# A change to a kernel

A Trainium2 kernel in raw Bass. Each change is traced through the code before it is run; then its result is given, and at the end why.

## The inputs

From the reference program:

~~~python
D_MODEL = 1024
BATCH = 1
SEQ = 512
DEPTH = 1
N_META = 16
POOL_WIDTH = D_MODEL // 2
POOL_WINDOWS = (2, 4, 8, 16)
POOL_GROUP = POOL_WIDTH // len(POOL_WINDOWS)
N_HEADS = 8
HEAD_DIM = 64
ATTN_WIDTH = N_HEADS * HEAD_DIM
Q_BLOCK = 128
RMS_EPS = 1e-6
IN_SIZES = (POOL_WIDTH, POOL_WIDTH, ATTN_WIDTH, ATTN_WIDTH, ATTN_WIDTH, ATTN_WIDTH, N_HEADS, D_MODEL, D_MODEL)
N_IN = 2 * POOL_WIDTH + 4 * ATTN_WIDTH + N_HEADS + 2 * D_MODEL
N_HEADS_2 = D_MODEL // HEAD_DIM
N_SB_HEADS = N_HEADS_2 // 2
N_CA_HEADS = N_HEADS_2 - N_SB_HEADS
D_SB = N_SB_HEADS * HEAD_DIM
D_CA = N_CA_HEADS * HEAD_DIM
D_IN = 3 * D_SB + 3 * D_CA
D_FF = 4 * D_MODEL
CHUNK = 64
LEFT_CHUNKS = 8
BAND = (LEFT_CHUNKS + 1) * CHUNK
REL_CLIP = 128
N_REL = 2 * REL_CLIP + 1
EPS = 1e-6
NEG_INF = -1e30
_drawn_inputs = setup_inputs
def setup_inputs(seed=0):
    out = dict(first_inputs(seed))
    for name, value in second_inputs(seed + 1).items():
        if name != "x":
            out[name + "_2"] = value
    return out
def setup_inputs(seed=0):
    import zlib
    import numpy as np
    out = dict(_drawn_inputs(seed))
    spreads = {}
    factors = {'meta_tokens': 3.465,
     'norm_g': 6.23,
     'final_norm_g': 2.872,
     'g_norm1_2': 8.0,
     'g_q_2': 8.0,
     'g_k_2': 8.0,
     'rel_bias_2': 8.0,
     'g_norm2_2': 8.0,
     'b_ada_2': 3.408}
    for name, (base, spread) in spreads.items():
        noise = np.random.default_rng([zlib.crc32(name.encode()), seed]).standard_normal(out[name].shape)
        drawn = base * np.exp(spread * noise) if base else spread * noise
        out[name] = __import__('jax').numpy.asarray(drawn.astype(out[name].dtype))
    for name, factor in factors.items():
        out[name] = (out[name] * factor).astype(out[name].dtype)
    return out
~~~

## The kernel

This version passes the check below. Parts that the changes do not touch are left out, as marked.

~~~python
from contextlib import ExitStack
import concourse.bass as bass
from concourse import mybir
F32 = mybir.dt.float32
F32R = mybir.dt.float32r
ALU = mybir.AluOpType
ACT = mybir.ActivationFunctionType
AX = mybir.AxisListType
D = 1024
SEQ = 512
META = 16
TOK = META + SEQ
# ... lines 13 to 28 left out
        for kh in range(2):
# ... lines 30 to 37 left out
        for kh in (1, 0):
# ... lines 39 to 46 left out
FG, CA, SB = range(8), range(8, 16), range(16, 24)
LAST_J = {h: -1 if h in FG else 0 for h in range(24)}
def n_score(h, i):
    return 4 * h + 4 - i
# ... lines 51 to 66 left out
AGE = dict(logits=1, max=2, exp=3, rcp=4, norm=5, sig=1, scan=3, weight=4, ph=1, pl=2, half=1, both=2, oh=3, ol=4,
# ... lines 68 to 72 left out
        for _ in range(n):
# ... lines 74 to 76 left out
def program(nc, x, xcols, wall, wf, poolw, params, fng, wada, crow_in, rel, out):
# ... lines 78 to 84 left out
    W_VCA, W_CA, W_VSB, W_SB, W_O, W_MLP = 28, 30, 34, 36, 40, 44
# ... lines 86 to 95 left out
    before = {W_OUT + 3: ("up", 16), W_VCA: ("up", 16), W_VCA + 1: over[W_OUT + 1], W_CA: over[W_OUT + 2],
              W_CA + 1: over[W_VCA + 1], W_MLP: ("value", n_turn(23, 0)), W_MLP + 2: over[W_O + 2]}
    for w_ in range(NH, NW):
        before.setdefault(w_, over[w_ - NH])
    with ExitStack() as ctx:
        def sb(name, shape, dt=F32, where=ctx):
            return where.enter_context(nc.sbuf_tensor(name, shape, dt))
        psum = ctx.enter_context(nc.psum_tensor("psum", [128, 8, 512], F32))
        bank = [psum[:, i, :] for i in range(8)]
# ... lines 105 to 129 left out
        mod = sb("mod", [128, 48])
# ... lines 131 to 134 left out
        c_ng, c_ps, c_g1, c_g2, c_gqk, c_bf, c_bada = (prm[:, 0:8], prm[:, 8:12], prm[:, 12:20], prm[:, 20:28],
# ... lines 136 to 163 left out
        x1 = sb("x1", [128, 4, D], where=w1)
# ... lines 165 to 167 left out
        ml = sb("ml", [128, 8, SEQ], F32R, where=w1a)
# ... lines 169 to 174 left out
        qk = sb("qk", [128, 2, 2, SEQ], where=b2a)
# ... lines 176 to 187 left out
        sq = two
        w2 = ExitStack()
        x2 = sb("x1b", [128, 4, D], where=w2)
        xn2 = sb("xnb", [128, 2, D], where=w2)
# ... lines 192 to 197 left out
        d = sems("dma_", "q0", "q1", "w0", "w1", "w2", "small", "wf", "pw", "c", "cb0", "cb1", "wa0", "wa1", "wa2", "wa3",
                 "crow",
                 "x0", "x1", "x2", "x3", "gf", "g0", "g1", "gt0", "gt1", "x4", "x5", "x6", "x7", "bt0", "bt1", "kd0", "kd1", "out")
        t = sems("pe_", "half", "ss0", "rb", "zh", "v", "f", "tpc", "za", "qz", "ku", "y", "g", "up", "out", "tp1",
                 "vca", "pq", "ss", "vsb", "o", "tp2", "w1", "w2", "score", "turn", "value")
        a = sems("act_", "wh", "sq0", "hh0", "rb", "hn", "wfh", "v", "f", "crow", "za", "qh", "kh", "z", "u", "zs", "yh", "g", "mh",
# ... lines 204 to 210 stand in the diff
            if w in (W_OUT + 3, W_VCA):
                i = 4 * (w - W_OUT - 3)
                return tuple(y[:, i:i + 4, :].rearrange("p a b -> p (a b)") for y in (ah, al))
            if w == W_MLP:
                return wx[:, 0, :], wx[:, 1, :]
            return wh[:, w % NH, :], wl[:, w % NH, :]
# ... lines 217 to 219 left out
        f_qk = {p: m for m, (kind, p) in enumerate(ORDER_1) if kind == "qk"}
        beats_f, first_f = beats_of(pieces_of(FG), [0] * 16 + [1] * 112 + [1, 2] * 16,
                                    lambda x: 0 if x is None else 16 * (f_qk[x[1] // 2] + 1) + 7)
        steps_s = 188
        beats_s, first_s = beats_of(
            pieces_of(CA) + pieces_of(SB), [1, 1, 1, 1, 2] * 22 + [1, 1] + [1, 2] * 24 + [2] * 7 + [4] * 5 + [1] * 16,
# ... lines 226 to 228 left out
        for x_ in beats_f + beats_s:
            if x_ and x_[0] == "T":
                n_ = n_turn(x_[1], x_[2])
                bk_ = (3, 6)[n_ % 2]
                turn_bank[n_] = (bk_, had[bk_])
                had[bk_] = n_
# ... lines 235 to 248 left out
        def off(h, i):
            m = META if h in FG else 0
            return sum(m + 128 * (j + 1) for j in range(i))
        PT = {0: 0, 1: 512, 2: 896, 3: 1152, -1: 1280}
        def head(h):
            if h in FG:
# ... lines 255 to 257 left out
        def block_p(h, i):
            m = META if h in FG else 0
            o = off(h, i)
            return head(h)[0][:, o:o + m + 128 * (i + 1)]
        def score_bank(h, i):
            return (4, 5, 4)[i] if h in FG else (5, 4, 5, 4)[i]
        def scores_at(h, i):
            m, n = META if h in FG else 0, 128 * (i + 1)
# ... lines 266 to 268 left out
        def small(h, i):
            c = 56 + 4 * (n_score(h, i) % 16)
            return sm[:, c:c + 1], sm[:, c + 1:c + 2], sm[:, c + 2:c + 3]
        def n_sb(h, i):
            return n_score(h, i) - 64
# ... lines 274 to 278 left out
            uppers[w_], lowers[w_] = {0: (0,), 1: (1,), 2: (2,), 3: (3,)}, {1: (0,), 2: (1,), 4: (2,), 5: (3,)}
        uppers[W_VSB + 1], lowers[W_VSB + 1] = {4: (0,), 5: (1,), 6: (2,), 7: (3,)}, {5: (0,), 6: (1,), 7: (2, 3)}
        uppers[W_O + 1], lowers[W_O + 1] = {3: (0,), 4: (1,), 5: (2,), 6: (3,)}, {4: (0,), 5: (1,), 6: (2,), 7: (3,)}
        def upper_at(w, s_):
            return uppers.get(w, UPPER).get(s_, ()) if w + 1 < NW else ()
        def lower_at(w, s_):
            return lowers.get(w, LOWER).get(s_, ()) if w + 1 < NW else ()
# ... lines 286 to 291 stand in the diff
                for part_ in range(2):
                    n_ = 16 * p_ + 8 * sub_ + part_
                    SB_UPPER.setdefault(n_ + 7, []).append((p_, sub_, part_))
                    SB_LOWER.setdefault(n_ + (9 if p_ == 3 and sub_ else 10), []).append((p_, sub_, part_))
        TURN_BANK_2 = ((1, 0), (4, 5))
        VSB_OUT = (79, 80, 91, 95)
        VSB_BANK, W_O_BANK = (0, 1, 2, 0), ((1, 0, 4, 5), (2, 3, 6, 7))
        def o_step(n):
            if n >= 184:
                return n - 184, 2
            m = (n - 160) % 12
            i, kt = (m // 4, 4 + m % 4) if m < 8 else ((m - 8) // 2, (m - 8) % 2)
            return 2 * ((n - 160) // 12) + i, kt
        def out_bank(h):
            return bank[2 if h in SB and h % 2 else 7]
# ... lines 307 to 329 left out
        def _(e):
# ... lines 331 to 344 left out
            def row_of_c(h):
                if h > 1:
                    e.wait_ge(v["score"], n_score(h - 2, 0))
                e.dma_start(cb[:, h % 2, :], crows[h:h + 1, :].to_broadcast([128, TOK])).then_inc(d[f"cb{h % 2}"], 16)
            def twice(p):
                _, _, *keys = stacks(p)
                for i, k in enumerate(keys):
                    if i < 2:
                        e.wait_ge(a["kh"], 2 * p + i + 1)
                    else:
                        e.wait_ge(v["kl"], 2 * p + i - 1)
# ... lines 356 to 371 left out
            for i in range(4):
                e.dma_start(x1[:, i, :], x[128 * i:128 * i + 128, :]).then_inc(d[f"x{i}"], 16)
            e.dma_start(gf[:, :], fng.to_broadcast([128, D])).then_inc(d["gf"], 16)
            loads_to(W_OUT + 3 + NR)
            for i in range(4):
                e.wait_ge(a["xk"], i + 1)
                e.dma_start(kept[i], x1[:, i, :]).then_inc(d[f"x{4 + i}"], 16)
            def table(h):
                if h > 9:
                    e.wait_ge(v["score"], n_score(h - 2, 0))
# ... lines 382 to 398 left out
            for i in range(4):
                e.wait_ge(d[f"x{4 + i}"], 32)
                e.dma_start(x2[:, i, :], kept[i]).then_inc(d[f"x{i}"], 16)
            loads_to(len(units))
        @block.scalar
        def _(e):
# ... lines 405 to 417 left out
            def first_unit(c, n, done):
                part = slice(512 * c, 512 * (c + n))
                e.dma_start(raw[:, 0, part], wall[0][:, part]).then_inc(d[done], 16)
            def h_raw(kt):
                e.wait_ge(d[f"x{kt}"], 16)
                if kt == 0:
                    e.wait_ge(d["small"], 16)
                e.activation(hh[:, kt, 0:TOK], xt[:, kt, :], ACT.Copy, scale=c_ng[:, kt:kt + 1]).then_inc(a["hh0"], 1)
# ... lines 426 to 429 left out
            def h_first(kt):
# ... lines 431 to 435 left out
                e.activation(hh[:, kt, 0:TOK], xt[:, kt, :], ACT.Copy, scale=c_ng[:, kt:kt + 1]).then_inc(a["hn"], 1)
            def values(i):
# ... lines 438 to 441 left out
                e.activation(v2[0:r, i, :, 0:64], bank[i if i < 4 else 7][0:r, :].rearrange("p (h c) -> p h c", h=8),
                             ACT.Copy, scale=sm[0:r, 48 + i:49 + i]).then_inc(a["v"], 1)
            e.dma_start(prm[:, :], params).then_inc(d["small"], 16)
# ... lines 445 to 481 left out
            e.activation(fe[:, :], fe[:, :], ACT.Exp, scale=-1.0).then_inc(a["f"], 1)
            e.wait_ge(a["f"], 2)
            e.activation(fe[:, :], fe[:, :], ACT.Ln, bias=1.0).then_inc(a["f"], 1)
# ... lines 485 to 498 left out
            def queries(p, src, scale, parts=(0, 1)):
                upper = stacks(p)
                if p > 1 and 0 in parts:
                    e.wait_ge(t["score"], 8 * p - 8)
                for i in parts:
                    e.activation(upper[i][64 * i:64 * i + 64, :], src[64 * i:64 * i + 64, :], ACT.Copy,
                                 scale=scale).then_inc(a["qh"], 1)
            def keys(p, src, parts=(0, 1)):
                _, _, *upper = stacks(p)
                for i in parts:
                    dst = upper[i][64 * i:64 * i + 64, :]
                    if p < 4:
                        dst = dst.rearrange("p (a b) -> p a b", a=2)
# ... lines 512 to 519 stand in the diff
                e.activation(block_p(h, i), block_p(h, i), ACT.Copy, scale=mx).then_inc(a["norm"], 1)
            def sigmoids(h, i):
                n = 128 * (i + 1)
                gg = gb[n_score(h, i) % 2]
                e.wait_ge(t["score"], n_score(h, i))
                e.wait_ge(t["turn"], n_turn(h - 2, 0))
                e.activation(block_p(h, i), scores_at(h, i), ACT.Sigmoid).then_inc(a["sig"], 1)
# ... lines 527 to 530 left out
                e.activation(gg[:, 512 - n:512], scores_at(h, i), ACT.Sigmoid, scale=-1.0).then_inc(a["sig1"], 1)
            def turned(h, j):
                _, ph, _, _, _ = head(h)
                rows, w_ = (128 if j >= 0 else META), 512 - 128 * max(j, 0)
                bk, _ = turn_bank[n_turn(h, j)]
                e.wait_ge(t["turn"], n_turn(h, j))
                if h == 8:
                    e.wait_ge(v["xn1"], 4)
                elif h > 0:
# ... lines 540 to 546 left out
            def out_upper(h):
                y = head(h)[4]
                if h in FG:
                    e.wait_ge(v["oz"], h // 2 + 1)
                else:
                    e.wait_ge(v["o"], h + 1)
                    e.wait_ge(t["vca"], 4)
                e.activation(ah[:, y, :], tmp[:, 1, :], ACT.Copy).then_inc(a["oh"], 1)
            def beat(flat, b_):
                def at(age):
                    return flat[b_ - age] if b_ >= age else None
                if (x_ := at(AGE["norm"])) and x_[0] == "S" and x_[1] not in SB:
                    normalize(*x_[1:])
                if ends(x_ := at(AGE["oh_fg"])) and x_[1] in FG and x_[1] % 2:
                    out_upper(x_[1])
                if ends(x_ := at(AGE["oh"])) and x_[1] not in FG and x_[1] % 2:
                    out_upper(x_[1])
                if (x_ := at(AGE["exp"])) and x_[0] == "S" and x_[1] not in SB:
                    exp(*x_[1:])
                if (x_ := at(AGE["sig"])) and x_[0] == "S" and x_[1] in SB:
                    sigmoids(*x_[1:])
                if (x_ := at(AGE["ph"])) and x_[0] == "T":
                    turned(*x_[1:])
                if ends(x_ := at(AGE["half"])):
                    half_out(x_[1])
            def pool_gate(p, part):
                if part == 0:
                    e.wait_ge(v["y"], p + 1)
                    e.activation(z_raw[p], z_raw[p], ACT.Sigmoid).then_inc(a["zs"], 1)
                else:
                    e.wait_ge(v["yz"], p + 1)
                    e.wait_ge(t["score"], n_score(7, 0))
# ... lines 579 to 648 left out
            def squares(i, part):
                n = 2 * i + part
                if part == 0:
                    e.wait_ge(v["x1"], 4 + i + 1)
                else:
                    e.wait_ge(v["yk"], i + 1)
                e.wait_ge(a["n1"], n) if n else e.wait_ge(v["tile"], 40)
                e.activation(products, scaled[:, i % 2, :] if part else x1[:, i, :], ACT.Square, scale=1.0 / 32,
                             accum_out=sm[:, 120 + n:121 + n]).then_inc(a["n1"], 1)
            def keep(i):
                e.wait_ge(g["rs1"], 3 * i + 3)
                e.activation(x1[:, i, :], scaled[:, i % 2, :], ACT.Copy, scale=sm[:, 128 + 2 * i:129 + 2 * i]).then_inc(a["xk"], 1)
            def h_upper(i, b):
                e.wait_ge(v["t1"], 2 * i + b + 1)
# ... lines 663 to 666 left out
            def vca(i):
                e.wait_ge(t["vca"], i + 1)
                e.activation(v_ca[:, i, :, 0:64], bank[VCA_BANK[i]].rearrange("p (h c) -> p h c", h=8),
                             ACT.Copy).then_inc(a["vca"], 1)
# ... lines 671 to 693 left out
            vca(0)
# ... lines 695 to 697 left out
            vca(1)
            h_upper(3, 0)
            h_upper(3, 1)
            upper(W_CA, 2)
            vca(2)
            upper(W_CA, 3)
            vca(3)
            e.preload_act_table_set("natural_log_exp_and_others")
# ... lines 706 to 722 stand in the diff
                        e.wait_ge(v["qn"], 2 * p - 7)
# ... lines 724 to 730 stand in the diff
                for b_ in range(first_s[n], first_s[n + 1]):
                    beat(beats_s, b_)
                if n < 64 and k % 8 == 7:
# ... lines 734 to 740 stand in the diff
                elif n in VSB_OUT:
                    i = VSB_OUT.index(n)
                    e.wait_ge(t["vsb"], i + 1)
                    if i == 0:
                        e.wait_ge(v["kl"], 16)
                    e.activation(v_sb[:, i, :, 0:64], bank[VSB_BANK[i]].rearrange("p (h c) -> p h c", h=8),
                                 ACT.Copy).then_inc(a["vsb"], 1)
                if 96 <= n < 176 and n - 96 in SB_UPPER:
                    for p, sub, part in SB_UPPER[n - 96]:
                        e.wait_ge(t["pq"], 8 + 2 * p + sub + 1)
                        if sub:
                            keys(8 + p, bank[0], (part,))
                        else:
                            if p == 1:
                                e.wait_ge(t["value"], n_turn(15, 0))
                            queries(8 + p, bank[1], 0.125, (part,))
            for b_ in range(first_s[steps_s], end_s):
                beat(beats_s, b_)
            def squares_2(ch, i):
                n = 4 * ch + i
                e.wait_ge(v["x2"], 2 * n + 2)
                e.wait_ge(a["n3"], n) if n else e.wait_ge(t["value"], n_turn(23, 0))
                e.activation(junk_2, x2[:, i, 512 * ch:512 * ch + 512], ACT.Square, scale=1.0 / 32,
                             accum_out=sm[:, 136 + n:137 + n]).then_inc(a["n3"], 1)
            def h_upper_2(i, b):
                e.wait_ge(v["t2"], 2 * i + b + 1)
# ... lines 767 to 794 left out
            def relu_sq(n):
# ... lines 796 to 798 left out
                else:
                    e.wait_ge(v["hl2"], 8)
# ... lines 801 to 806 left out
            for q in range(4):
# ... lines 808 to 821 left out
                for m in range(4):
                    w = W_MLP + 8 * q + 4 + m
                    for s_ in range(8):
                        slot(w, s_)
                        if q == 3 and m % 2 and s_ % 2:
                            ch, i = m // 2, s_ // 2
                            e.wait_ge(v["x3"], 2 * (24 + 4 * ch + i) + 2)
                            e.dma_start(out[128 * i:128 * i + 128, 512 * ch:512 * ch + 512],
                                        x2[:, i, 512 * ch:512 * ch + 512]).then_inc(d["out"], 16)
            e.wait_ge(d["out"], 16 * 8)
        @block.vector
        def _(e):
# ... lines 834 to 838 left out
            def sum_up(m):
# ... lines 840 to 842 left out
                if m == 40:
                    e.wait_ge(t["score"], n_score(23, 0))
                e.tensor_tensor_reduce(out=products, in0=src, in1=crow, scale=1.0, scalar=0.0, op0=ALU.mult,
                                       op1=ALU.add, accum_out=sm[:, m:m + 1]).then_inc(v["tile"], 1)
                if m in (23, 39, 47):
                    lo = {23: 0, 39: 24, 47: 40}[m]
                    e.wait_ge(v["tile"], m + 1)
                    e.tensor_tensor(mod[:, lo:m + 1], sm[:, lo:m + 1], c_bada[:, lo:m + 1], ALU.add).then_inc(v["mod"], 1)
                if m in (23, 39):
                    s_ = m // 24
                    e.wait_ge(v["mod"], s_ + 1)
                    e.scalar_tensor_tensor(cols[:, s_, :], mod[:, 24 * s_ + 8:24 * s_ + 16], 1.0, (c_g1, c_g2)[s_],
                                           ALU.add, ALU.mult).then_inc(v["ada"], 1)
# ... lines 856 to 860 left out
            def h_lower_raw(kt):
                e.wait_ge(a["hh0"], kt + 1)
                e.scalar_tensor_tensor(hl[:, kt, 0:TOK], xt[:, kt, :], c_ng[:, kt:kt + 1], hh[:, kt, 0:TOK].bitcast(F32),
                                       ALU.mult, ALU.subtract).then_inc(v["hl0"], 1)
            def normed_first(kt):
                e.wait_ge(a["rb"], 1)
                e.tensor_tensor(xt[:, kt, :], xt[:, kt, :], rs[:, :], ALU.mult).then_inc(v["xn0"], 1)
            def h_lower_first(kt):
                e.wait_ge(a["hn"], kt + 1)
                e.scalar_tensor_tensor(hl[:, kt, 0:TOK], xt[:, kt, :], c_ng[:, kt:kt + 1], hh[:, kt, 0:TOK].bitcast(F32),
                                       ALU.mult, ALU.subtract).then_inc(v["hn"], 1)
# ... lines 872 to 878 left out
            def add_squares(kt):
# ... lines 880 to 882 left out
                e.tensor_tensor(acc[:, :], sqs[:, 0, :] if kt == 1 else acc[:, :], sqs[:, kt % 2, :],
                                ALU.add).then_inc(v["acc"], 1)
# ... lines 885 to 902 left out
            e.tensor_scalar(sm[0:META, 52:53], bank[4][0:META, 8:9], 1.0 / D, EPS, ALU.mult,
                            ALU.add).then_inc(v["ss0"], 1)
            e.wait_ge(g["rs0"], 2)
            for i in range(4):
                e.tensor_scalar(dg[:, i, :], ident[:, :], sm[:, 48 + i:49 + i], None, ALU.mult).then_inc(v["dg"], 1)
            e.tensor_scalar(dg[0:META, 4, 0:META], ident[0:META, 0:META], sm[0:META, 52:53], None,
                            ALU.mult).then_inc(v["dg"], 1)
# ... lines 910 to 918 left out
            e.tensor_tensor(fa[:, 0:META], bank[6][:, 0:META], rs[:, 0:META], ALU.mult).then_inc(v["f"], 1)
            e.tensor_tensor(fa[:, META:TOK], bank[5], rs[:, META:TOK], ALU.mult).then_inc(v["f"], 1)
            e.wait_ge(v["f"], 2)
            e.tensor_scalar(fa[:, :], fa[:, :], c_bf, None, ALU.add).then_inc(v["f"], 1)
# ... lines 923 to 927 left out
            e.tensor_tensor_scan(fc[:, :], ones[:, 0:1].to_broadcast([128, TOK]), fa[:, :], 0.0, ALU.mult, ALU.add).then_inc(v["scan"], 1)
            def gate(n):
                e.wait_ge(t["za"], n + 1)
                e.tensor_tensor(za[:, n, :], bank[n % 2], rs[:, META:TOK], ALU.mult).then_inc(v["za"], 1)
            def silu(n):
                e.wait_ge(a["za"], n + 1)
                e.tensor_tensor(za[:, n, :], tmp[:, n % 2, :], za[:, n, :], ALU.mult).then_inc(v["za"], 1)
# ... lines 935 to 956 left out
            def queries(p, src, scale, parts=(0, 1)):
                both = stacks(p)
                for i in parts:
                    rows, other = slice(64 * i, 64 * i + 64), slice(64 - 64 * i, 128 - 64 * i)
                    e.wait_ge(a["qh"], 2 * p + i + 1)
                    e.scalar_tensor_tensor(both[i][other, :], src[rows, :], scale, both[i][rows, :].bitcast(F32),
                                           ALU.mult, ALU.subtract).then_inc(v["ql"], 1)
            def keys(p, src, parts=(0, 1)):
                _, _, *both = stacks(p)
                for i in parts:
                    rows = slice(64 * i, 64 * i + 64)
                    dst, upper_ = both[2 + i][rows, :], both[i][rows, :].bitcast(F32)
                    if p < 4:
                        dst, upper_ = (x_.rearrange("p (a b) -> p a b", a=2) for x_ in (dst, upper_))
                    e.wait_ge(a["kh"], 2 * p + i + 1)
# ... lines 972 to 978 stand in the diff
                        e.wait_ge(d[f"cb{h % 2}"], 16 * (h // 2 + 1))
                        if h > 1:
                            e.wait_ge(t["turn"], n_turn(h - 2, -1))
                        elif h == 0:
                            e.wait_ge(v["cc"], 1)
                            e.wait_ge(t["f"], 2)
                    e.scalar_tensor_tensor(block_p(h, i), scores_at(h, i), ccol[:, i, h:h + 1],
                                           cb[:, h % 2, 0:META + n], ALU.add, ALU.subtract).then_inc(v["score"], 1)
                else:
                    if i == 3:
                        e.wait_ge(g["bt"], h - 7)
# ... lines 990 to 1005 stand in the diff
                e.reciprocal(mx, su).then_inc(v["rcp"], 1)
            def sticks(h, i):
                n = 128 * (i + 1)
                gg = gb[n_score(h, i) % 2][:, 512 - n:512]
                e.wait_ge(g["mask1"], 2 * n_sb(h, i))
                e.tensor_tensor_scan(gg[:, ::-1], gg[:, ::-1], ones[:, 0:1].to_broadcast([128, n]), 1.0, ALU.mult,
                                     ALU.mult).then_inc(v["scan_s"], 1)
            def stick_weights(h, i):
# ... lines 1014 to 1017 left out
                e.tensor_tensor(block_p(h, i), block_p(h, i), gb[n_score(h, i) % 2][:, 513 - n:513],
                                ALU.mult).then_inc(v["pw"], 1)
            def turned(h, j):
                _, ph, pl, _, _ = head(h)
                rows, w_ = (128 if j >= 0 else META), 512 - 128 * max(j, 0)
                bk, _ = turn_bank[n_turn(h, j)]
# ... lines 1024 to 1027 left out
            def both_out(h):
# ... lines 1029 to 1032 left out
                e.tensor_tensor(tmp[par:par + 64, 1, :], out_bank(h)[0:64, :], tmp[0:64, 0, :],
                                ALU.add).then_inc(v["o"], 1)
            def out_gate(h):
                e.wait_ge(v["o"], h + 1)
                e.tensor_tensor(tmp[:, 1, :], tmp[:, 1, :], za[:, h // 2, :], ALU.mult).then_inc(v["oz"], 1)
# ... lines 1038 to 1042 left out
            def beat(flat, b_):
                def at(age):
                    return flat[b_ - age] if b_ >= age else None
                if ends(x_ := at(AGE["ol_fg"])) and x_[1] in FG and x_[1] % 2:
                    out_lower(x_[1])
                if ends(x_ := at(AGE["ol"])) and x_[1] not in FG and x_[1] % 2:
                    out_lower(x_[1])
                if (x_ := at(AGE["weight"])) and x_[0] == "S" and x_[1] in SB:
                    stick_weights(*x_[1:])
                if (x_ := at(AGE["rcp"])) and x_[0] == "S" and x_[1] not in SB:
                    inverse_sum(*x_[1:])
                if (x_ := at(AGE["scan"])) and x_[0] == "S" and x_[1] in SB:
# ... lines 1055 to 1061 stand in the diff
                if ends(x_ := at(AGE["both"])):
                    both_out(x_[1])
                if (x_ := at(AGE["logits"])) and x_[0] == "S" and x_[1] not in SB:
                    logits(*x_[1:])
            def pool_sums(p, s_):
                n = p * (p + 3) // 2
# ... lines 1068 to 1075 left out
                if s_ <= p:
                    e.tensor_tensor(us[s_ % 2][:, lo:TOK], src[:, lo:TOK], src[:, lo - dd:TOK - dd],
                                    ALU.add).then_inc(v["u"], 1)
                else:
                    e.scalar_tensor_tensor(us[(p + 1) % 2][:, META:TOK], us[p % 2][:, META:TOK], 1.0 / (2 << p),
                                           ub[:, META:TOK], ALU.mult, ALU.subtract).then_inc(v["u"], 1)
            def pool_out(p):
                e.wait_ge(t["y"], p + 1)
                e.scalar_tensor_tensor(y_raw[p], bank[2 if p == 3 else 0], c_ps[:, p:p + 1], z_raw[p], ALU.mult,
                                       ALU.mult).then_inc(v["y"], 1)
            def pool_gate(p, part):
                if part == 0:
                    e.wait_ge(a["zs"], p + 1)
                    e.tensor_tensor(y_raw[p], y_raw[p], z_raw[p], ALU.mult).then_inc(v["yz"], 1)
# ... lines 1090 to 1092 left out
            for n in range(steps_f):
# ... lines 1094 to 1096 left out
                if k == 9 and n < 128 and ORDER_1[n // 16][0] == "qk":
                    queries(ORDER_1[n // 16][1], bank[0], 0.125)
                if k == 1 and 16 <= n < 144 and ORDER_1[n // 16 - 1][0] == "qk":
# ... lines 1100 to 1116 left out
            e.tensor_tensor(crow, crow, products, ALU.mult).then_inc(v["crow"], 1)
            def merge(ee, i):
# ... lines 1119 to 1121 left out
                if i % 2 == 0:
                    if n:
                        e.wait_ge(a["mh"], n)
                        e.wait_ge(v["ml"], n)
                    else:
                        e.wait_ge(v["yl"], 4)
                e.tensor_tensor(two[:, i % 2, :], bank[up_bank(ee, i)], sg[:, i, :], ALU.mult).then_inc(v["m"], 1)
                if i % 2:
                    e.wait_ge(v["m"], 3 * n + 2)
                    e.tensor_tensor(two[:, 0, :], two[:, 0, :], two[:, 1, :], ALU.add).then_inc(v["m"], 1)
            def merge_lower(n):
                e.wait_ge(a["mh"], n + 1)
                e.tensor_tensor(ml[:, n, :], two[:, 0, :], mh[:, n, :].bitcast(F32), ALU.subtract).then_inc(v["ml"], 1)
# ... lines 1135 to 1148 left out
            def residual_1(ch, i):
# ... lines 1150 to 1153 left out
                e.tensor_tensor(o, bank[OUT_BANK[ch][i]], o, ALU.add).then_inc(v["x1"], 1)
# ... lines 1155 to 1162 left out
            def scale(i):
                if i > 1:
                    e.wait_ge(a["xk"], i - 1)
                    e.wait_ge(v["xn1"], i - 1)
# ... lines 1167 to 1169 left out
                e.wait_ge(v["x1"], 4 + i + 1)
                e.tensor_tensor(scaled[:, i % 2, :], x1[:, i, :], gf[:, :], ALU.mult).then_inc(v["yk"], 1)
            def norms(i):
                e.wait_ge(g["rs1"], 3 * i + 3)
                e.wait_ge(t["tp1"], i) if i else e.wait_ge(v["ol"], 4)
                e.tensor_scalar(normed, scaled[:, i % 2, :], sm[:, 129 + 2 * i:130 + 2 * i], None,
                                ALU.mult).then_inc(v["xn1"], 1)
            def h_mod(i, b):
                e.wait_ge(t["tp1"], i + 1)
                if i:
                    e.wait_ge(v["hl1"], 2 * i + b - 1)
                elif b == 0:
                    e.wait_ge(v["ada"], 1)
                    e.wait_ge(v["ml"], 8)
                for k in range(4):
                    kt = 4 * b + k
                    ins = e.tensor_scalar(two[:, b, 128 * k:128 * k + 128], bank[TURN_BANK[i % 2][b]][:, 128 * k:128 * k + 128],
                                          cols[:, 0, kt:kt + 1], mod[:, kt:kt + 1], ALU.mult, ALU.add)
                ins.then_inc(v["t1"], 1)
            def h_lower(i, b):
                e.wait_ge(a["hh1"], 2 * i + b + 1)
                part = (slice(None), slice(4 * b, 4 * b + 4), slice(META + 128 * i, META + 128 * i + 128))
                e.tensor_tensor(hl[part], two[:, b, :].rearrange("p (k c) -> p k c", k=4), hh[part].bitcast(F32),
                                ALU.subtract).then_inc(v["hl1"], 1)
            def vca(i):
                e.wait_ge(a["vca"], i + 1)
                e.tensor_tensor(v_ca[:, i, :, 64:128], bank[VCA_BANK[i]].rearrange("p (h c) -> p h c", h=8),
                                v_ca[:, i, :, 0:64].bitcast(F32), ALU.subtract).then_inc(v["vca"], 1)
# ... lines 1198 to 1200 left out
            scale(0)
# ... lines 1202 to 1205 left out
            scale(1)
# ... lines 1207 to 1209 left out
            scale(2)
# ... lines 1211 to 1216 left out
            scale(3)
# ... lines 1218 to 1224 left out
            vca(0)
# ... lines 1226 to 1230 left out
            vca(1)
# ... lines 1232 to 1234 left out
            h_lower(3, 1)
            lower(W_CA, 2)
            vca(2)
            lower(W_CA, 3)
            vca(3)
            for n in range(steps_s):
# ... lines 1241 to 1256 stand in the diff
                    if sub:
                        keys(8 + p, bank[0], (part,))
                    else:
# ... lines 1260 to 1277 stand in the diff
                                    v_sb[:, i, :, 0:64].bitcast(F32), ALU.subtract).then_inc(v["vsb"], 1)
            for b_ in range(first_s[steps_s], end_s):
                beat(beats_s, b_)
            def add_gated(j, bk, ready, n, ch, i, sem):
                o = x2[:, i, 512 * ch:512 * ch + 512]
                dst = tmp[:, n % 2, :]
# ... lines 1284 to 1287 left out
                elif n == 0:
# ... lines 1289 to 1293 left out
                e.tensor_tensor(dst, bank[bk], gt[:, j, 512 * ch:512 * ch + 512], ALU.mult).then_inc(sem, 1)
                e.wait_ge(sem, 2 * n + 1)
                e.tensor_tensor(o, o, dst, ALU.add).then_inc(sem, 1)
            def norm_2(i):
# ... lines 1298 to 1300 left out
                e.tensor_scalar(xn2[:, i % 2, :], x2[:, i, :], sm[:, 144 + i:145 + i], None,
                                ALU.mult).then_inc(v["xn2"], 1)
            def h_mod_2(i, b):
                e.wait_ge(t["tp2"], i + 1)
                if i:
                    e.wait_ge(v["hl2"], 2 * i + b - 1)
                elif b == 0:
                    e.wait_ge(v["ada"], 2)
                    e.wait_ge(v["qn"], 8)
                for k in range(4):
                    kt = 4 * b + k
                    ins = e.tensor_scalar(two[:, b, 128 * k:128 * k + 128],
                                          bank[TURN_BANK_2[i % 2][b]][:, 128 * k:128 * k + 128],
                                          cols[:, 1, kt:kt + 1], mod[:, 24 + kt:25 + kt], ALU.mult, ALU.add)
                ins.then_inc(v["t2"], 1)
            def h_lower_2(i, b):
                e.wait_ge(a["hh2"], 2 * i + b + 1)
                part = (slice(None), slice(4 * b, 4 * b + 4), slice(META + 128 * i, META + 128 * i + 128))
                e.tensor_tensor(hl[part], two[:, b, :].rearrange("p (k c) -> p k c", k=4), hh[part].bitcast(F32),
                                ALU.subtract).then_inc(v["hl2"], 1)
            def out_sum(ch, i):
                add_gated(0, W_O_BANK[ch][i], t["o"], 4 * ch + i, ch, i, v["x2"])
# ... lines 1323 to 1362 left out
            def square(n):
# ... lines 1364 to 1366 left out
                else:
                    e.wait_ge(v["score"], 64)
                e.scalar_tensor_tensor(s2[n % 2], bank[w1_bank(n)], 0.0, two[:, n % 2, :], ALU.max,
                                       ALU.mult).then_inc(v["r2"], 1)
# ... lines 1371 to 1397 left out
        def _(e):
# ... lines 1399 to 1413 left out
            def mask_fg(h, i):
                p = block_p(h, i)
                n = p.shape[1]
                e.wait_ge(v["score"], n_score(h, i))
                e.affine_select(out=p[:, n - 128:n], in_=p[:, n - 128:n], compare_op=ALU.is_ge, fill=NEG, base=0,
                                pattern=[[-1, 128]], channel_multiplier=1).then_inc(g["mask"], 1)
# ... lines 1420 to 1428 left out
            def gate_rows(s_):
                e.wait_ge(v["mod"], 2 * s_ + 1)
# ... lines 1431 to 1447 left out
            def load_tile(m):
                if m in range(4, 40) or m > 43:
                    e.wait_ge(v["tile"], m - 3)
                dst, loaded, _ = tile_of(m)
# ... lines 1452 to 1454 left out
            for i in range(4):
# ... lines 1456 to 1458 left out
                e.tensor_scalar(r[:, 0:1], m1, EPS, None, ALU.add).then_inc(g["rs1"], 1)
                e.wait_ge(a["n1"], 2 * i + 2)
                e.wait_ge(g["rs1"], 3 * i + 1)
                e.tensor_scalar(r[:, 1:2], r[:, 0:1], EPS, m2, ALU.mult, ALU.add).then_inc(g["rs1"], 1)
# ... lines 1463 to 1489 left out
        def _(e):
# ... lines 1491 to 1576 left out
            def score(h, i):
# ... lines 1578 to 1625 left out
            def value(h, j):
                _, ph, pl, vals, _ = head(h)
                i0, rows, w_ = max(j, 0), (128 if j >= 0 else META), 512 - 128 * max(j, 0)
                lhs = vals[0:rows, j if j >= 0 else 4, :]
                if j == 3:
                    if h == 0:
                        e.wait_ge(v["v"], 5)
                    elif h == 8:
                        e.wait_ge(v["vca"], 4)
                    elif h == 16:
                        e.wait_ge(v["vsb"], 4)
                    if h == 17:
                        e.wait_ge(v["vsb"], 3)
# ... lines 1639 to 1650 left out
            def product(p):
# ... lines 1652 to 1656 left out
                else:
                    m = [kind for kind in ORDER_1].index(("uz", p)) + 1
                    e.wait_ge(*((a["z"], ORDER_1[m][1] + 1) if ORDER_1[m][0] == "uz" else (v["ql"], 2 * ORDER_1[m][1] + 2)))
                e.matmul(bank[2 if p == 3 else 0], pw[:, 128 * p:128 * p + 128], us[(p + 1) % 2][:, META:TOK],
                         start=True, stop=True).then_inc(t["y"], 1)
            for m in range(8):
                w = W_1 + m
                for k in range(16):
                    n = 16 * m + k
                    if k == 0:
# ... lines 1667 to 1671 left out
                        else:
                            e.wait_ge(v["ql"], 2 * ORDER_1[m - 1][1] + 2)
                        if m > 1 and ORDER_1[m - 2][0] == "uz":
                            e.wait_ge(v["y"], ORDER_1[m - 2][1] + 1)
                    if k == 8:
# ... lines 1677 to 1681 left out
                        else:
                            e.wait_ge(v["kl"], 2 * ORDER_1[m - 1][1] + 2)
# ... lines 1684 to 1745 left out
            for kh in range(2):
                w = W_OUT + kh
                for i in range(4):
                    if kh == 0 and i == 0:
                        e.wait_ge(v["m"], 22)
                    if kh == 0 and i == 3:
                        e.wait_ge(v["turn"], n_turn(7, -1))
                    for k in range(4):
                        if i == 0:
                            e.wait_ge(v["wl"], 4 * w + k + 1)
                            e.wait_ge(v["ml"], 4 * kh + k + 1)
                        ins = by_rows(w, k, 4 * kh + k, bank[OUT_BANK[0][i]], (mh, ml), 128 * i, 128,
                                      kh == 0 and k == 0, kh == 1 and k == 3)
                    if kh:
                        ins.then_inc(t["out"], 1)
                if kh == 0:
                    ins.then_inc(t["half"], 1)
            def out_block(i):
                if i == 0:
                    e.wait_ge(v["m"], 24)
                for kt in range(8):
# ... lines 1767 to 1769 left out
                    ins = by_rows(w, kt % 4, kt, bank[OUT_BANK[1][i]], (mh, ml), 128 * i, 128, kt == 0, kt == 7)
                ins.then_inc(t["out"], 1)
            def turn_block(i):
                e.wait_ge(v["xn1"], i + 1)
                if i < 2:
                    e.wait_ge(v["x1"], 2 * i + 2)
                else:
                    e.wait_ge(v["t1"], 2 * i - 2)
# ... lines 1778 to 1781 left out
            def vca_block(i):
                for kt in range(8):
# ... lines 1784 to 1786 left out
                    if kt % 4 == 0:
                        e.wait_ge(v["hl1"], 2 * i + kt // 4 + 1)
                    ins = by_rows(w, kt % 4, kt, bank[VCA_BANK[i]], (hh, hl), META + 128 * i, 128, kt == 0, kt == 7)
                ins.then_inc(t["vca"], 1)
# ... lines 1791 to 1799 left out
            turn_block(3)
            vca_block(2)
            vca_block(3)
            for n in range(steps_s):
                w, k = W_CA + n // 16, n % 16
                if n < 64:
# ... lines 1806 to 1813 stand in the diff
                    if k % 8 == 7:
                        ins.then_inc(t["pq"], 1)
                elif n < 96:
# ... lines 1817 to 1823 stand in the diff
                    if i == 3 and kt == 3:
                        ins.then_inc(t["half"], 1)
                    if kt == 7:
                        ins.then_inc(t["vsb"], 1)
                elif n < 160:
                    p, sub = (n - 96) // 16, k // 8
                    if k % 8 == 0:
                        if p:
                            e.wait_ge(v["kl"] if sub else v["ql"], 16 + 2 * p)
                        else:
                            e.wait_ge(v["vsb"], 4 if sub else 2)
# ... lines 1835 to 1837 left out
                else:
                    i, kt = o_step(n)
                    w = W_O + (kt < 4)
                    if kt == 4:
                        e.wait_ge(*((v["ql"], 24), (v["kl"], 24), (a["sig1"], 32), (a["sig1"], 32))[i])
                    if i == 0:
                        e.wait_ge(v["wl"], 4 * w + kt % 4 + 1)
                        e.wait_ge(v["ol"], 8 if kt > 3 else 9 + kt)
# ... lines 1846 to 1853 stand in the diff
                    else:
                        e.wait_ge(v["vca"], 3)
                    e.matmul(bank[2], blk[:, :], sq[:, sub, :], start=True, stop=True).then_inc(t["ss"], 1)
                for b_ in range(first_s[n], first_s[n + 1]):
                    beat(beats_s[b_])
            for b_ in range(first_s[steps_s], end_s):
# ... lines 1860 to 1864 left out
            def turn_2(i):
                e.wait_ge(v["xn2"], i + 1)
                if i > 1:
                    e.wait_ge(v["t2"], 2 * i - 2)
                for kt in range(8):
                    ins = e.transpose(bank[TURN_BANK_2[i % 2][kt // 4]][:, 128 * (kt % 4):128 * (kt % 4) + 128],
                                      xn2[:, i % 2, 128 * kt:128 * kt + 128], ident[:, :])
# ... lines 1872 to 1891 left out
            def hidden(sub, c0, n):
                for k in range(8):
                    if c0 == 0 and sub == 1 and k == 2:
                        turn_2(3)
                    if c0 == 0 and k % 4 == 0:
                        e.wait_ge(v["hl2"], 5 + k // 4)
                    elif k % 4 == 0:
                        e.wait_ge(v["hl2"], 7 + k // 4)
# ... lines 1900 to 1906 left out
            for q in range(4):
# ... lines 1908 to 1918 left out
                for m in range(4):
                    w, ch, kh = W_MLP + 8 * q + 4 + m, m // 2, m % 2
                    for i in range(4):
                        for k in range(4):
                            if i == 0:
                                e.wait_ge(v["wl"], 4 * w + k + 1)
                                if ch == 0:
                                    e.wait_ge(v["sl"], 8 * q + 4 * kh + k + 1)
# ... lines 1927 to 1979 left out
~~~

## The check

Each version is built for the chip and then run in the instruction-level simulator with its race detector on. The run must end, and the outputs must be finite and agree with the reference within bounds. A version can fail by a data race, a semaphore race, a deadlock, NaN or inf, wrong values, a read of memory that it has not written, or a refusal by the build. The simulator fills memory that was never written with NaN and refuses most reads of bytes that still belong to an earlier tile.

## Change 1, to the kernel above

~~~diff
--- before.py
+++ after.py
@@ -204,7 +204,7 @@
                  "n1", "xk", "hh1", "vca", "sq", "ln", "sq_s", "vsb", "n3", "hh2", "r", "sh",
                  "exp", "norm", "sig", "sig1", "turn", "o", "oh")
         v = sems("dve_", "wl", "acc", "ss0", "dg", "xn0", "hl0", "hn", "wfl", "v", "f", "scan", "crow", "cc", "za", "u", "y", "yz", "yl", "m",
-                 "ml", "tile", "mod", "ada", "x1", "yk", "xn1", "t1", "hl1", "vca", "q", "qn", "ql", "kl", "vsb", "x2", "xn2", "t2", "hl2",
+                 "ml", "tile", "mod", "ada", "x1", "yk", "xn1", "t1", "hl1", "vca", "qn", "ql", "kl", "vsb", "x2", "xn2", "t2", "hl2",
                  "r2", "sl", "x3", "score", "max", "rcp", "scan_s", "pw", "turn", "o", "oz", "ol")
         g = sems("pool_", "const", "rs0", "rs1", "rs3", "mask", "mask1", "bt", "gb")
         def home(w):
@@ -286,6 +286,8 @@
         def vsb_step(n):
             m = n - 64
             return (m % 2, m // 2) if m < 16 else (2 + m // 4 % 2, m % 4 + 4 * ((m - 16) // 8))
+        SQUARES = {8 * n_ + 7: (n_ // 2, n_ % 2) for n_ in range(8)}
+        LAG_SUM, LAG_ROOT, LAG_NORM = 2, 3, 4
         SB_UPPER, SB_LOWER = {}, {}
         for p_ in range(4):
             for sub_ in range(2):
@@ -512,8 +514,12 @@
                     e.activation(dst, src[64 * i:64 * i + 64], ACT.Copy).then_inc(a["kh"], 1)
             def exp(h, i):
                 mx, su, nmx = small(h, i)
-                e.wait_ge(v["max"], n_score(h, i))
-                e.activation(block_p(h, i), block_p(h, i), ACT.Exp, bias=nmx, accum_out=su).then_inc(a["exp"], 1)
+                if h in FG:
+                    e.wait_ge(v["max"], n_score(h, i))
+                else:
+                    e.wait_ge(v["score"], n_score(h, i))
+                e.activation(block_p(h, i), block_p(h, i), ACT.Exp, bias=nmx, scale=1.0 if h in FG else -1.0,
+                             accum_out=su).then_inc(a["exp"], 1)
             def normalize(h, i):
                 mx, su, nmx = small(h, i)
                 e.wait_ge(v["rcp"], n_score(h, i))
@@ -706,17 +712,14 @@
             def inverse(p, sub):
                 e.wait_ge(t["ss"], 2 * p + sub + 1)
                 e.activation(sq[:, sub, :], bank[2], ACT.Ln, scale=1.0 / 64, bias=eps[:, :]).then_inc(a["ln"], 1)
+                e.wait_ge(a["ln"], 2 * p + sub + 1)
+                e.activation(sq[:, sub, :], sq[:, sub, :], ACT.Exp, scale=-0.5).then_inc(a["sq_s"], 1)
             for n in range(steps_s):
                 w, k = W_CA + n // 16, n % 16
                 if k % 2:
                     slot(w, k // 2)
-                if 16 <= n < 80:
-                    if k == 2:
-                        inverse(n // 16 - 1, 0)
-                    if k == 4:
-                        inverse(n // 16 - 1, 1)
-                        e.wait_ge(a["ln"], 2 * (n // 16))
-                        e.activation(sq[:, :, :], sq[:, :, :], ACT.Exp, scale=-0.5).then_inc(a["sq_s"], 1)
+                if n - LAG_ROOT in SQUARES:
+                    inverse(*SQUARES[n - LAG_ROOT])
                 if 16 <= n < 80 and k in (6, 8, 10, 12):
                     p, part = 3 + n // 16, (k // 2 - 3) % 2
                     if k < 10:
@@ -724,7 +727,7 @@
                         if k == 6 and p == 4:
                             e.wait_ge(v["yk"], 4)
                             e.wait_ge(v["xn1"], 4)
-                        queries(p, qk[:, p % 2, 0, :], 1.0, (part,))
+                        queries(p, qk[:, p % 2, 0, :], 0.125, (part,))
                     else:
                         e.wait_ge(v["qn"], 2 * p - 6)
                         keys(p, qk[:, p % 2, 1, :], (part,))
@@ -734,7 +737,7 @@
                     p, sub = n // 16, k // 8
                     e.wait_ge(t["pq"], 2 * p + sub + 1)
                     if p:
-                        e.wait_ge(v["qn"], 2 * p)
+                        e.wait_ge(v["qn"], 2 * p + sub - 1)
                     else:
                         e.wait_ge(v["hl1"], 8)
                     e.activation(sq[:, sub, :], bank[sub], ACT.Square).then_inc(a["sq"], 1)
@@ -972,7 +975,7 @@
                     e.tensor_tensor(dst, src[rows], upper_, ALU.subtract).then_inc(v["kl"], 1)
             def logits(h, i):
                 n = 128 * (i + 1)
-                mx, _, _ = small(h, i)
+                _, _, nmx = small(h, i)
                 e.wait_ge(t["score"], n_score(h, i))
                 if h in FG:
                     if i == 3:
@@ -990,16 +993,12 @@
                         if h > 9:
                             e.wait_ge(t["turn"], n_turn(h - 2, 0))
                     e.tensor_tensor_reduce(out=block_p(h, i), in0=scores_at(h, i), in1=bt[h % 2][:, 512 - n:512],
-                                           scale=1.0, scalar=-3.0e38, op0=ALU.add, op1=ALU.max,
-                                           accum_out=mx).then_inc(v["score"], 1)
+                                           scale=-1.0, scalar=3.0e38, op0=ALU.add, op1=ALU.min,
+                                           accum_out=nmx).then_inc(v["score"], 1)
             def maximum(h, i):
-                mx, _, nmx = small(h, i)
-                if h in FG:
-                    e.wait_ge(g["mask"], n_score(h, i))
-                    e.tensor_reduce(nmx, block_p(h, i), AX.X, ALU.max, negate=True).then_inc(v["max"], 1)
-                else:
-                    e.wait_ge(v["score"], n_score(h, i))
-                    e.tensor_scalar(nmx, mx, -1.0, None, ALU.mult).then_inc(v["max"], 1)
+                _, _, nmx = small(h, i)
+                e.wait_ge(g["mask"], n_score(h, i))
+                e.tensor_reduce(nmx, block_p(h, i), AX.X, ALU.max, negate=True).then_inc(v["max"], 1)
             def inverse_sum(h, i):
                 mx, su, _ = small(h, i)
                 e.wait_ge(a["exp"], n_score(h, i))
@@ -1055,7 +1054,7 @@
                     sticks(*x_[1:])
                 if ends(x_ := at(AGE["gate"])) and x_[1] in FG and x_[1] % 2:
                     out_gate(x_[1])
-                if (x_ := at(AGE["max"])) and x_[0] == "S" and x_[1] not in SB:
+                if (x_ := at(AGE["max"])) and x_[0] == "S" and x_[1] in FG:
                     maximum(*x_[1:])
                 if (x_ := at(AGE["pl"])) and x_[0] == "T":
                     turned(*x_[1:])
@@ -1241,16 +1240,21 @@
                 w, k = W_CA + n // 16, n % 16
                 if k % 2:
                     slot(w, k // 2)
-                if 16 <= n < 80 and k in (5, 6):
-                    p, sub = n // 16 - 1, k - 5
-                    e.wait_ge(a["sq_s"], p + 1)
-                    e.wait_ge(v["q"], 2 * p + sub + 1)
-                    e.tensor_tensor(qk[:, p % 2, sub, :], qk[:, p % 2, sub, :], sq[:, sub, :],
-                                    ALU.mult).then_inc(v["qn"], 1)
+                if n - LAG_NORM in SQUARES:
+                    p, sub = SQUARES[n - LAG_NORM]
+                    e.wait_ge(a["sq_s"], 2 * p + sub + 1)
+                    if sub == 0 and p == 0:
+                        for j in range(4):
+                            e.wait_ge(d[f"x{4 + j}"], 32)
+                    if sub == 0 and p > 1:
+                        e.wait_ge(a["kh"], 2 * p + 6)
+                        e.wait_ge(v["kl"], 2 * p + 6)
+                    e.scalar_tensor_tensor(qk[:, p % 2, sub, :], bank[sub], c_gqk[:, sub:sub + 1], sq[:, sub, :],
+                                           ALU.mult, ALU.mult).then_inc(v["qn"], 1)
                 if 16 <= n < 80 and k in (7, 9, 11, 13):
                     p, part = 3 + n // 16, (k // 2 - 3) % 2
                     if k < 10:
-                        queries(p, qk[:, p % 2, 0, :], 1.0, (part,))
+                        queries(p, qk[:, p % 2, 0, :], 0.125, (part,))
                     else:
                         keys(p, qk[:, p % 2, 1, :], (part,))
                 for p, sub, part in SB_LOWER.get(n - 96, ()):
@@ -1260,18 +1264,7 @@
                         queries(8 + p, bank[1], 0.125, (part,))
                 for b_ in range(first_s[n], first_s[n + 1]):
                     beat(beats_s, b_)
-                if n < 64 and k % 8 == 7:
-                    p, sub = n // 16, k // 8
-                    e.wait_ge(a["sq"], 2 * p + sub + 1)
-                    if sub == 0 and p == 0:
-                        for j in range(4):
-                            e.wait_ge(d[f"x{4 + j}"], 32)
-                    if sub == 0 and p > 1:
-                        e.wait_ge(a["kh"], 2 * p + 6)
-                        e.wait_ge(v["kl"], 2 * p + 6)
-                    e.tensor_scalar(qk[:, p % 2, sub, :], bank[sub], c_gqk[:, sub:sub + 1], (0.125, 1.0)[sub],
-                                    ALU.mult, ALU.mult).then_inc(v["q"], 1)
-                elif n in VSB_OUT:
+                if n in VSB_OUT:
                     i = VSB_OUT.index(n)
                     e.wait_ge(a["vsb"], i + 1)
                     e.tensor_tensor(v_sb[:, i, :, 64:128], bank[VSB_BANK[i]].rearrange("p (h c) -> p h c", h=8),
@@ -1806,8 +1799,7 @@
                     p, sub = n // 16, k // 8
                     if k % 8 == 0:
                         if p:
-                            e.wait_ge(v["q"], 2 * p + sub - 1)
-                            e.wait_ge(a["sq"], 2 * p + sub - 1)
+                            e.wait_ge(v["qn"], 2 * p + sub - 1)
                         else:
                             e.wait_ge(v["vca"], sub + 1)
                     ins = by_cols(w, sub, k % 8, bank[sub], META, SEQ, k % 8 == 0, k % 8 == 7, sub == 0)
@@ -1817,7 +1809,7 @@
                     i, kt = vsb_step(n)
                     w = W_VSB + kt // 4
                     if kt == 0:
-                        e.wait_ge(*((v["q"], 7), (v["q"], 8), (a["ln"], 8), (v["vsb"], 1))[i])
+                        e.wait_ge(*((v["qn"], 7), (v["qn"], 8), (a["ln"], 8), (v["vsb"], 1))[i])
                     if i == 0:
                         e.wait_ge(v["wl"], 4 * w + kt % 4 + 1)
                     ins = by_rows(w, kt % 4, kt, bank[VSB_BANK[i]], (hh, hl), META + 128 * i, 128, kt == 0, kt == 7)
@@ -1846,8 +1838,8 @@
                     ins = by_rows(w, kt % 4, kt, bank[W_O_BANK[0][i]], (ah, al), 128 * i, 128, kt == 4, False)
                     if i == 3 and kt == 7:
                         ins.then_inc(t["half"], 1)
-                if 16 <= n < 80 and k in (1, 3):
-                    p, sub = n // 16 - 1, k // 2
+                if n - LAG_SUM in SQUARES:
+                    p, sub = SQUARES[n - LAG_SUM]
                     e.wait_ge(a["sq"], 2 * p + sub + 1)
                     if p or sub:
                         e.wait_ge(a["ln"], 2 * p + sub)
~~~

### Trace

**1. Hunks in order.**
- Semaphore list: `v["q"]` is removed.
- Tables: `SQUARES` = {7:(0,0), 15:(0,1), …, 55:(3,0), 63:(3,1)}, with lags 2, 3 and 4.
- ACT `exp`: `CA` heads wait on `v["score"]` and use scale -1.
- ACT `inverse`: Ln then Exp per half of `sq`, with `a["sq_s"]` now rising once per half. It runs at `n - 3 in SQUARES`.
- ACT `queries`: scale 0.125 from `qk`.
- ACT Square: waits `v["qn"] >= 2p+sub-1`.
- DVE `logits`: negated output, min into `nmx`. `maximum` is FG only.
- DVE: one `scalar_tensor_tensor` from `bank[sub]`, `c_gqk` and `sq` into `qk`, at `n - 4 in SQUARES`. The old `tensor_scalar` at k%8==7 is gone.
- PE: projection banks wait on `qn`. The first vsb waits become `(qn,7)`, `(qn,8)`. The sum matmul runs at `n - 2 in SQUARES`.

**2. Negated logits.** With op0 add, scale -1 and op1 min, `block_p` holds -(s+b) and `nmx` holds min(-(s+b)) = -max. `Exp(-1·block + nmx)` gives exp(s+b-max), the value wanted. The seed 3.0e38 is neutral for min. `exp` waits `v["score"] >= n_score(h,i)`, the increment carried by the very instruction that writes both operands.

**3. Reuse of `nmx`.** Slots repeat every 16 scores. Could `logits` number n overwrite `nmx` before `exp` number n-16 reads it? DVE's `inverse_sum` for n-16 comes three beats after its logits and waits `a["exp"] >= n-16`. It therefore precedes logits n on the same engine, and the slot is free. `mx` is now written only by the reciprocal and read by `normalize`.

**4. `max` counts.** FG heads produce 32 increments and `exp` waits for n_score up to 32. Removing the `CA` heads' increments leaves no printed waiter short.

**5. First norm, (0,0).** PE step 7 ends bank 0, so `pq`=1. ACT step 7 squares into `sq[:,0]`, giving `a["sq"]`=1. PE step 9 waits sq>=1 and `v["vca"]`>=3, then writes bank 2, so `ss`=1. ACT step 10 waits ss>=1, runs Ln (`ln`=1), waits ln>=1 and runs Exp (`sq_s`=1). DVE step 11 waits sq_s>=1 and reads bank 0 and `sq[:,0]`, giving `qn`=1. PE step 16 (p=1, sub=0) waits `qn >= 1` before rewriting bank 0. Both the Square and the DVE read lie behind that value.

**6. Operand rules.** The new `scalar_tensor_tensor` has one PSUM tensor (`bank[sub]`), one SBUF tensor (`sq`) and a [128,1] scalar in SBUF. The Trainium skill's PSUM page allows VectorE at most one tensor input from PSUM, and pointer scalars do not count. The operand placement respects that limit.

**7. Middle trip, (1,1).** PE step 24 waits qn>=2. That comes from DVE step 19, which needs ACT step 18, which needs PE step 17. ACT step 31 overwrites `sq[:,1]` after `qn >= 2`, so the reader (0,1) is finished. PE step 33 waits sq>=4 and ln>=3 before bank 2 is rewritten. Every dependency points to an earlier step.

**8. `qk` reuse.** (2,0) is written at DVE step 43, after `kh >= 10` and `kl >= 10`. The readers of `qk[:,0]` for p=0 are queries and keys of pair 4, at steps 22 to 29, and their last increments are kh=10 and kl=10. (2,1) follows on the same engine. The first write still waits for the `x4`..`x7` transfers.

**9. Scale of queries.** Previously 0.125 was applied when `qk` was written. Now it is applied once in each of ACT's and DVE's `queries`, and the lower half subtracts the upper from the same scaled source. The factor appears exactly once, and key halves stay unscaled.

**10. Last trip, (3,1).** This norm straddles the boundary n=64, where PE changes branch. PE step 63 ends bank 1 (`pq`=8), and ACT step 63 squares it after qn>=6 (`a["sq"]`=8). The sum matmul for (3,1) needs n-2=63, so it is issued in PE step 65. What does PE do earlier in step 65? `vsb_step(65)`: m=1, m<16, result (1 % 2, 1 // 2) = (1, 0). So i=1, kt=0, and the line

`e.wait_ge(*((v["qn"], 7), (v["qn"], 8), (a["ln"], 8), (v["vsb"], 1))[i])`

selects `v["qn"] >= 8`. This stands in the `elif n < 96` branch, ahead of `if n - LAG_SUM in SQUARES` in the same loop body.

**11. Can `qn` reach 8 without that matmul?** The eight norm instructions on DVE each add one. The eighth is (3,1), at DVE step 67, behind `a["sq_s"] >= 8`. The eighth `sq_s` is ACT step 66, `inverse(3,1)`, behind `t["ss"] >= 8`. The eighth `ss` is the PE matmul at the end of step 65. Could ss already be 8? Sum matmuls issued by then are at steps 9, 17, 25, 33, 41, 49 and 57, which is seven. Inverse (0,0) waits for ss 1 and the last waits for 8, so the numbering starts at zero in this loop.

The cycle is: PE wait qn>=8, then DVE (3,1), ACT inverse(3,1), PE sum (3,1), which is queued behind the PE wait. PE blocks in program order, so the sum never issues.

**12. Why the old waits did not close this cycle.** The old line waited on `v["q"] >= 8`, incremented by a `tensor_scalar` at DVE step 63 that needed only `a["sq"] >= 8`. It did not depend on the sum matmul. The new producer of `qn` does.

**13. Neighbouring waits.** Step 64 takes i=0, kt=0 and waits qn>=7. (3,0) is summed at PE step 57, rooted at ACT 58 and normed at DVE 59, so step 64 passes. For i=2, step 80 waits ln>=8, which would be met if step 65 were. Only step 65 is circular.

**14. Weighing.** Nothing found in steps 2 to 9 fails before step 65. The circular wait at PE step 65 does not depend on timing: qn stays at 7, ss at 7 and sq_s at 7, while PE, ACT and DVE wait on one another. The forecast is a deadlock, certain on every schedule.

Verdict before the run: it deadlocks (chance of passing: 2 in 100).

### Result

The version deadlocked.

~~~text
DeadlockException: Deadlock detected!
simulate(): machine quiescent with 33 timeline(s) still parked — deadlock:
  core 0 I-1309: parked on SemWait { wait: SyncWait { sync_type: semaphore, id: 151, ant_name: Some("pe_ss"), wait_mode: sem_ge_imm, wait_value: Some(8), wait_reg: None }, receive_overhead_ns: 8 }
  core 0 I-230: parked on SemWait { wait: SyncWait { sync_type: semaphore, id: 171, ant_name: Some("act_kh"), wait_mode: sem_ge_imm, wait_value: Some(15), wait_reg: None }, receive_overhead_ns: 0 }
  core 0 I-3581: parked on SemWait { wait: SyncWait { sync_type: semaphore, id: 157, ant_name: Some("pe_score"), wait_mode: sem_ge_imm, wait_value: Some(48), wait_reg: None }, receive_overhead_ns: 7 }
[cut]
~~~

## Trying a fix

Steps 10 and 11 found it: the wait for pe_ss at 8 is `inverse(3, 1)`, and `vsb_step(65)` holds PE at qn 8. Issuing the sum first is insufficient: DVE beats before step 67 need PE beats from step 65. Block 1 must start later.

~~~diff
--- before.py
+++ after.py
@@ -286,4 +286,6 @@
         def vsb_step(n):
             m = n - 64
+            if m < 8:
+                return m // 4, m % 4
             return (m % 2, m // 2) if m < 16 else (2 + m // 4 % 2, m % 4 + 4 * ((m - 16) // 8))
         SQUARES = {8 * n_ + 7: (n_ // 2, n_ % 2) for n_ in range(8)}
~~~

PE steps 64 to 67 fill bank 0 with kt 0 to 3, the sum issues at step 65, and bank 1 waits at step 68, after all beats that DVE step 67 can need. Block 0 still takes each weight piece first; steps 72 onward are unchanged. Its pieces 1 to 3 are wanted earlier, but likely are ready by step 63. The remaining risk is a later fault in the negated logits or a left-out waiter. Chance of passing: 85 in 100.

The patched version passed the check.

The run confirms that starting block 1 at step 68 lets the loop finish; it was not run on a chip. The patch cures the fault: the eighth sum, and the beats that DVE step 67 can need, now precede the wait on `qn` 8. It gives up the alternation of blocks 0 and 1 in steps 64 to 71. That issuing the sum first is insufficient rests on left-out lines (`beats_of` and the beat lists) and was not tried. No other printed place needs mending.

## Why change 1 failed

The deciding rule comes from the code: a queue's later instruction cannot meet its own earlier wait. Before the change the wait was on `v["q"]`, whose producer needed only the square, `a["sq"]`, and not the sum of (3, 1). The Trainium skill's page on debugging hangs names unsatisfiable semaphore waits as a cause, and its TensorE page keeps matmuls in program order, so a chip would hang too (not run).

The trace in hindsight. The forecast was right, and by the right cause. Steps 10 and 11 decided it, and step 12 correctly explains why `v["q"]` was safe. Recounted: sums at 9, 17, 25, 33, 41, 49, 57; the eighth root at 66; the eighth norm at 67; step 64 needs only 7, supplied at 59. The patched version keeps the negated logits and the single 0.125, so its pass supports steps 2 and 9 in the simulator.

To carry over. When a wait is moved to a semaphore whose producer sits at the end of a longer cross-engine chain, check that every link of the chain on the waiting engine's own queue is issued before the wait, counting also what the other engines need for the instructions ahead of their links, above all where a lagged schedule crosses into the next branch of the loop.
